# A change to a kernel

A Trainium2 kernel in raw Bass. Each change is traced through the code before it is run; then its result is given, and at the end why.

## The inputs

From the reference program:

~~~python
D_MODEL = 1024
BATCH = 1
SEQ = 256
DEPTH = 2
HEAD_DIM = 128
QBLOCK = 128
A_HEADS = 4
A_KV_RANK = 256
IDX_HEADS = 4
IDX_DIM = 64
DSA_TOPK = 256
B_HEADS = 4
CMP_LEN = 32
CMP_STRIDE = 16
SEL_BLOCK = 64
N_SEL = 8
WINDOW = 512
C_HEADS = 8
NUM_BUCKETS = 32
MAX_DISTANCE = 128
D_FF = 2816
N_EXPERTS = 8
TOP_K = 2
EXPERT_FF = 3584
RMS_EPS = 1e-6
NEG_BIG = -1e30
N_EVEN = (DEPTH + 1) // 2
N_ODD = DEPTH // 2
EVEN_SPLITS = (A_HEADS * HEAD_DIM, A_KV_RANK, IDX_HEADS * IDX_DIM, IDX_DIM, IDX_HEADS,
               B_HEADS * HEAD_DIM, 6 * HEAD_DIM, 3 * B_HEADS)
EVEN_IN = sum(EVEN_SPLITS)
MIX_EVEN = (A_HEADS + B_HEADS) * HEAD_DIM
MIX_ODD = C_HEADS * HEAD_DIM
kernel_name = 'hybrid_dsa_nsa_stickbreak_moe'
_drawn_inputs = setup_inputs
def setup_inputs(seed: int = 0) -> dict:
    key = jax.random.key(seed)
    ks = jax.random.split(key, 32)
    f32 = jnp.float32
    def nrm(k, shape, scale):
        return jax.random.normal(k, shape, f32) * scale
    def gain(k, shape):
        return 1.0 + 0.02 * jax.random.normal(k, shape, f32)
    hd = HEAD_DIM
    return {
        'x': nrm(ks[0], (BATCH, SEQ, D_MODEL), 1.0),
        'rel_bias': nrm(ks[1], (NUM_BUCKETS, A_HEADS + B_HEADS), 0.2),
        'ev_norm_mix': gain(ks[2], (N_EVEN, D_MODEL)),
        'ev_w_in': nrm(ks[3], (N_EVEN, D_MODEL, EVEN_IN), D_MODEL ** -0.5),
        'ev_kv_norm': gain(ks[4], (N_EVEN, A_KV_RANK)),
        'ev_w_uk': nrm(ks[5], (N_EVEN, A_KV_RANK, hd), A_KV_RANK ** -0.5),
        'ev_w_uv': nrm(ks[6], (N_EVEN, A_KV_RANK, hd), A_KV_RANK ** -0.5),
        'ev_cmp_pos': nrm(ks[7], (N_EVEN, 2, CMP_LEN, hd), 0.02),
        'ev_cmp_w1': nrm(ks[8], (N_EVEN, 2, CMP_LEN * hd, hd), (CMP_LEN * hd) ** -0.5),
        'ev_cmp_w2': nrm(ks[9], (N_EVEN, 2, hd, hd), hd ** -0.5),
        'ev_w_out': nrm(ks[10], (N_EVEN, MIX_EVEN, D_MODEL), MIX_EVEN ** -0.5),
        'ev_norm_ffn': gain(ks[11], (N_EVEN, D_MODEL)),
        'ev_w_gate': nrm(ks[12], (N_EVEN, D_MODEL, D_FF), D_MODEL ** -0.5),
        'ev_w_up': nrm(ks[13], (N_EVEN, D_MODEL, D_FF), D_MODEL ** -0.5),
        'ev_w_down': nrm(ks[14], (N_EVEN, D_FF, D_MODEL), D_FF ** -0.5),
        'od_norm_mix': gain(ks[15], (N_ODD, D_MODEL)),
        'od_w_qkv': nrm(ks[16], (N_ODD, D_MODEL, 3 * MIX_ODD), D_MODEL ** -0.5),
        'od_w_out': nrm(ks[17], (N_ODD, MIX_ODD, D_MODEL), MIX_ODD ** -0.5),
        'od_norm_ffn': gain(ks[18], (N_ODD, D_MODEL)),
        'od_w_router': nrm(ks[19], (N_ODD, D_MODEL, N_EXPERTS), D_MODEL ** -0.5),
        'od_w_gate': nrm(ks[20], (N_ODD, N_EXPERTS, D_MODEL, EXPERT_FF), D_MODEL ** -0.5),
        'od_w_up': nrm(ks[21], (N_ODD, N_EXPERTS, D_MODEL, EXPERT_FF), D_MODEL ** -0.5),
        'od_w_down': nrm(ks[22], (N_ODD, N_EXPERTS, EXPERT_FF, D_MODEL), EXPERT_FF ** -0.5),
        'final_norm': gain(ks[23], (D_MODEL,)),
    }
def setup_inputs(seed=0):
    import zlib
    import numpy as np
    out = dict(_drawn_inputs(seed))
    spreads = {}
    factors = {'ev_kv_norm': 8.0,
     'ev_cmp_pos': 4.459,
     'od_norm_ffn': 2.718,
     'final_norm': 8.401,
     'od_norm_mix': 3.641}
    for name, (base, spread) in spreads.items():
        noise = np.random.default_rng([zlib.crc32(name.encode()), seed]).standard_normal(out[name].shape)
        drawn = base * np.exp(spread * noise) if base else spread * noise
        out[name] = __import__('jax').numpy.asarray(drawn.astype(out[name].dtype))
    for name, factor in factors.items():
        out[name] = (out[name] * factor).astype(out[name].dtype)
    return out
~~~

## The kernel

This version passes the check below. Parts that the changes do not touch are left out, as marked.

~~~python
from contextlib import ExitStack
import numpy as np
import concourse.bass as bass
from concourse import mybir
F32 = mybir.dt.float32
F32R = mybir.dt.float32r
ALU = mybir.AluOpType
ACT = mybir.ActivationFunctionType
AX = mybir.AxisListType
P = 128
SEQ = 256
D = 1024
KD = D // P
T = SEQ // P
# ... lines 15 to 27 left out
NE = 8
EPS = 1e-6
NEG = -1e30
UNSEEN = -1e38
TAKEN = -3e38
# ... lines 33 to 91 left out
def build(nc, x_d, rel_bias, ev_norm_mix, ev_w_in, ev_kv_norm, ev_w_uk, ev_w_uv, ev_cmp_pos, ev_cmp_w1,
# ... lines 93 to 130 left out
    U_MOE = len(units)
# ... lines 132 to 134 left out
    U_END = U_MOE + NE * PER
# ... lines 136 to 143 left out
    def landed(n):
        if n < U_MOE:
            return landed_at[n]
        return slot_total[n % R] + 16 * len([m for m in range(U_MOE, n + 1) if m % R == n % R])
    def shape_of(n):
        if n < U_MOE:
            return units[n][1:]
        kind, c, _ = moe_order[(n - U_MOE) % PER]
        w = D if kind == "down" else MOE_CHUNKS[c][1]
        return UNIT // w, w
    def slot_of(n):
        return n % H if n < U_MOE else (n - U_MOE) % HM
    def frees_slot(n):
        if n < U_MOE:
            return n - H + 1
        if n >= U_MOE + HM:
# ... lines 160 to 162 left out
        return max(m for m in range(U_MOE) if slot_of(m) == slot_of(n)) + 1
    buckets_d = nc.inline_tensor(bucket_rows(), "bucket_rows").ap()
    diag_d = nc.dram_tensor("bias_by_distance", [CH, SEQ + P], F32).ap()
    with ExitStack() as ctx:
        def sb(name, shape, dt=F32):
            return ctx.enter_context(nc.sbuf_tensor(name, shape, dt))
# ... lines 169 to 174 left out
        work = sb("work", [P, 4, D])
# ... lines 176 to 186 left out
        xs_hi = nc.alloc_sbuf_tensor_at("xs_hi", [P, T, D], F32R, offset=arena_at)
        xs_lo = nc.alloc_sbuf_tensor_at("xs_lo", [P, T, D], F32R, offset=arena_at + 4 * KD * SEQ)
# ... lines 189 to 205 left out
        w2 = sb("w2", [P, 2, HD])
        pos_sb = sb("pos_sb", [CMP_LEN, 2, HD])
        posT = sb("posT", [P, 2, CMP_LEN])
        kv_gain = sb("kv_gain", [P, RANK])
        wr = sb("wr", [P, KD, NE])
        wr_hi = sb("wr_hi", [P, KD * NE + P], F32R)
        wr_lo = sb("wr_lo", [P, KD * NE + P], F32R)
        small = sb("small", [P, T, 16])
        gates = sb("gates", [P, T, 12])
        stat = sb("stat", [P, 8])
        hid = sb("hid", [NCP, 2 * HD])
        hidT = sb("hidT", [P, 2, NCP])
        ckT = sb("ckT", [P, NCP])
        cv = sb("cv", [NCP, HD])
        negmax = sb("negmax", [P, 2, 4])
        expsum = sb("expsum", [P, 2, 4])
        inv = sb("inv", [P, 2, 4])
        top8 = sb("top8", [P, 8])
        rlog = sb("rlog", [P, T, 16])
# ... lines 225 to 230 stand in the diff
        rpick = sb("rpick", [P, T, 16])
        rplace = sb("rplace", [P, T, 16])
        rcount = sb("rcount", [P, NE])
        most = sb("most", [1, 1])
        most_i = sb("most_i", [1, 1], mybir.dt.int32)
        iota = sb("iota", [P, P])
        before = sb("before", [P, P])
        place = sb("place", [P, T, P], F32R)
        placeT = sb("placeT", [P, SEQ], F32R)
        ones = sb("ones", [P, SEQ])
        root = sb("root", [P, 1])
        idle_sb = sb("idle_sb", [P, W], F32R)
        ps = ctx.enter_context(nc.psum_tensor("ps", [P, 8, W], F32))
        iqT = kv[:, 0:2 * SEQ].rearrange("p (b s) -> p b s", b=2)
        ikT = kv[:, 2 * SEQ:3 * SEQ]
        akT = kv[:, 3 * SEQ:4 * SEQ]
        skT = kv[:, 4 * SEQ:5 * SEQ]
        wkT = kv[:, 5 * SEQ:6 * SEQ]
        av = kv[:, 6 * SEQ:7 * SEQ].rearrange("p (t d) -> p t d", t=T)
# ... lines 250 to 253 left out
        def blk_part(part, j):
            first = (2 * part + j) * CMP_LEN * NCP
            return blk[:, first:first + CMP_LEN * NCP]
        def blk_window(part, j, place):
            first = ((2 * part + j) * CMP_LEN + place) * NCP
# ... lines 259 to 263 left out
        hankel = work[:, 2:4, :].rearrange("p a (b s) -> p (a b) s", s=SEQ)
# ... lines 265 to 276 left out
        xs_ready = sem("xs_ready")
# ... lines 278 to 339 left out
        router_max = sem("router_max")
        router_exp = sem("router_exp")
# ... lines 342 to 344 left out
        xs_hi_ready = sem("xs_hi_ready")
        xs_lo_ready = sem("xs_lo_ready")
        picks_ready = sem("picks_ready")
        places_done = sem("places_done")
        count_ready = sem("count_ready")
# ... lines 350 to 365 left out
        dve_chain = sem("dve_chain")
# ... lines 367 to 386 left out
        def logit_tile(b, n):
            return work[:, b % 2, :].rearrange("p (h s) -> p h s", h=4)[:, :, 0:n]
        def prob_tile(b, n):
            return work[:, 2 + b % 2, :].rearrange("p (h s) -> p h s", h=4)[:, :, 0:n]
# ... lines 391 to 412 left out
        def first_of(e):
            return U_MOE + e * PER
# ... lines 415 to 418 left out
        def dense_h(c):
            return hd if c % 2 else work[:, 2:4, :]
        def few(eng):
            eng.wait_ge(count_ready, 1)
            return eng.value_load(most_i[0:1, 0:1], min_val=0, max_val=SEQ) <= P
        @block.sync
        def _(sp):
# ... lines 426 to 442 left out
            for t in range(T):
                sp.wait_ge(out_ready, t + 1)
                sp.dma_start(out_d[0, P * t:P * t + P, :], work[:, t, :]).then_inc(out_stored, 16)
# ... lines 446 to 450 left out
        def _(pool):
# ... lines 452 to 454 left out
            pool.affine_select(out=ident[:], in_=ident[:], compare_op=ALU.not_equal, fill=1.0, base=0,
                               pattern=[[-1, P]], channel_multiplier=1).then_inc(ident_ready, 1)
            pool.wait_ge(flip_ready, 1)
            pool.affine_select(out=flip[:], in_=flip[:], compare_op=ALU.not_equal, fill=1.0, base=-(P - 1),
# ... lines 459 to 461 left out
            pool.memset(before[:], 1.0).then_inc(iota_ready, 1)
            pool.wait_ge(iota_ready, 2)
            pool.affine_select(out=before[:], in_=before[:], compare_op=ALU.is_gt, fill=0.0, base=0,
# ... lines 465 to 471 left out
            pool.affine_select(out=bias_kT[:], in_=bias_kT[:], compare_op=ALU.is_ge, fill=NEG, base=P,
                               pattern=[[0, 8], [-1, SEQ]], channel_multiplier=1).then_inc(bias_masked, 1)
            pool.wait_ge(gates_ready, 1)
            pool.affine_select(out=gates[:, 0, 0:BH], in_=gates[:, 0, 0:BH], compare_op=ALU.is_ge, fill=0.0,
                               base=-(CMP_LEN - 1), pattern=[[0, BH]], channel_multiplier=1)\
                .then_inc(gates_masked, 1)
            for i, t in enumerate((1, 0)):
                pool.wait_ge(idx_summed, i + 1)
                n = P * (t + 1)
                pool.affine_select(out=iscore[:, t, 0:n], in_=iscore[:, t, 0:n], compare_op=ALU.is_ge, fill=UNSEEN,
                                   base=P * t, pattern=[[-1, n]], channel_multiplier=1).then_inc(idx_masked, 1)
            pool.wait_ge(xs_ready, 2)
            pool.dma_start(gain[:, 0, :], row_to_all(gains[2])).then_inc(gain_loaded[2], 16)
            pool.wait_ge(xs_ready, 4)
            pool.dma_start(gain[:, 1, :], row_to_all(gains[3])).then_inc(gain_loaded[3], 16)
            pool.wait_ge(xs_ready, 6)
            pool.dma_start(gain[:, 0, :], row_to_all(gains[4])).then_inc(gain_loaded[4], 16)
            for b in range(NSTICK + 1):
                if b < NSTICK:
# ... lines 491 to 493 left out
                    pool.affine_select(out=lt, in_=lt, compare_op=ALU.is_gt, fill=1.0, base=0,
                                       pattern=[[0, 4], [-1, P]], channel_multiplier=1).then_inc(rest_masked, 1)
                if b:
# ... lines 497 to 499 left out
                    pool.affine_select(out=pt, in_=pt, compare_op=ALU.is_gt, fill=0.0, base=0,
                                       pattern=[[0, 4], [-1, P]], channel_multiplier=1).then_inc(stick_masked, 1)
        @block.scalar
        def _(act):
# ... lines 504 to 507 left out
            def split(n, e=None):
# ... lines 509 to 511 left out
                act.activation(unit(hi, n), unit(raw, n), ACT.Copy).then_inc(hi_ready, 1)
            def splits_to(n):
                while done[0] < n:
                    split(done[0])
                    done[0] += 1
            def norm_std(count, col=0, tile1=None):
                act.activation(root[:], root[:], ACT.Sqrt)
                if tile1 is not None:
                    for signal, value in tile1:
                        act.wait_ge(signal, value)
                    act.activation(work[:, 1, :], x[:, 1, :], ACT.Square, accum_out=stat[:, 1:2])\
# ... lines 523 to 525 left out
            def xT_high(i):
                for b in range(4):
                    act.wait_ge(xT_done, 4 * i + b + 1)
                    act.activation(xT_hi[:, 2 * b:2 * b + 2, :],
                                   ps[:, b, :].rearrange("p (k s) -> p k s", k=2), ACT.Copy)\
# ... lines 531 to 533 left out
            splits_to(1)
# ... lines 535 to 542 left out
            splits_to(2)
            act.wait_ge(diag_done, 1)
            act.activation(diag_sb[:], ps[0:CH, 7, 0:SEQ + P], ACT.Copy).then_inc(diag_copied, 1)
            splits_to(H)
            def projected(n, ahead=2):
                splits_to(n + ahead)
                act.wait_ge(units_used, n)
            projected(2)
            act.activation(iqT, score_psum(0, SEQ)[:, 0:2, :], ACT.Copy).then_inc(proj_copied, 1)
            act.activation(ikT, ps[:, 1, 0:SEQ], ACT.Copy).then_inc(proj_copied, 1)
            projected(4)
            act.activation(qT[:, 0:4, :], score_psum(2, SEQ), ACT.Copy).then_inc(proj_copied, 1)
            for a in range(4):
                act.wait_ge(bias_flipped, a + 1)
                act.activation(bias_kT[:, 2 * a:2 * a + 2, :], ps[:, 4 + a, :].rearrange("p (h s) -> p h s", h=2),
                               ACT.Copy).then_inc(bias_copied, 1)
            projected(6)
            act.activation(tok[:], ps[:, 4:6, :], ACT.Copy).then_inc(proj_copied, 1)
# ... lines 561 to 571 left out
            act.activation(qT[:, 4:8, :], score_psum(2, SEQ), ACT.Copy).then_inc(proj_copied, 1)
            act.wait_ge(latT_done, 1)
            act.activation(latT[:], ps[:, 4, :].rearrange("p (k s) -> p k s", k=2), ACT.Copy)\
                .then_inc(latT_copied, 1)
            projected(10, 1)
            act.activation(rawT, score_psum(0, SEQ)[:, 0:2, :], ACT.Copy).then_inc(proj_copied, 1)
            act.activation(kv[:, 4 * SEQ:6 * SEQ].rearrange("p (b s) -> p b s", b=2),
                           score_psum(0, SEQ)[:, 2:4, :], ACT.Copy).then_inc(proj_copied, 1)
            act.wait_ge(akv_done, 1)
            act.activation(akT, ps[:, 5, 0:SEQ], ACT.Copy).then_inc(akv_copied, 1)
            act.activation(av, ps[:, 5, SEQ:W].rearrange("p (t d) -> p t d", t=T), ACT.Copy).then_inc(akv_copied, 1)
            for j in range(2):
                act.wait_ge(blk_made, j + 1)
                act.activation(blk_part(0, j), work[:, 1, W * j:W * j + W], ACT.Copy).then_inc(blk_hi_ready, 1)
            splits_to(U_CMP + 3)
# ... lines 587 to 593 left out
            def copy_probT(b, n, bank):
                act.wait_ge(probT_done, b + 1)
                if n < P:
                    act.activation(probT[0:n, 0], ps[0:n, bank, :].rearrange("p (h q) -> p h q", h=4),
                                   ACT.Copy).then_inc(probT_copied, 1)
                else:
                    act.activation(probT[:, 0:n // P], ps[:, bank:bank + n // P, :].rearrange("p t (h q) -> p t h q", h=4),
                                   ACT.Copy).then_inc(probT_copied, 1)
            def heads_hi(g, heads, t, bank):
                act.activation(xT_hi[:, heads, P * t:P * t + P], ps[:, bank, :].rearrange("p (h q) -> p h q", h=4),
                               ACT.Copy).then_inc(oT_hi_ready, 1)
            exps(0)
            exps(1)
            splits_to(U_CMP + 4)
            for b in range(NBATCH):
                copy_probT(b, keys(b), 4)
                if b == 3:
                    act.wait_ge(ckv_done, 1)
                    act.activation(ckT[:, 0:NCMP], ps[:, 7, 0:NCMP], ACT.Copy).then_inc(ckv_copied, 1)
                    act.activation(cv[0:NCMP, :], ps[0:NCMP, 7, HD:2 * HD], ACT.Copy).then_inc(ckv_copied, 1)
# ... lines 614 to 622 left out
                if b < 3:
                    splits_to(U_CMP + 5 + b)
                if b == 2:
                    act.wait_ge(hidT_done, 1)
                    act.activation(hidT[:], ps[:, 7, 2 * HD:2 * HD + 2 * NCP].rearrange("p (j n) -> p j n", j=2),
                                   ACT.Copy).then_inc(hidT_copied, 1)
            splits_to(U_FFN + H - 1)
            def ffn(chunks, first):
                ends = bounds(chunks)
                total = len(ffn_order(chunks))
                def to(n):
                    splits_to(first + min(n, total))
                def hT_high(c, t):
                    w = chunks[c][1]
                    act.wait_ge(hT_done, T * c + t + 1)
                    act.activation(hT_hi[:, 0:w // P, P * t:P * t + P],
                                   ps[:, 7, 0:w].rearrange("p (j q) -> p j q", q=P), ACT.Copy)\
                        .then_inc(hT_hi_ready, 1)
                for c, (g_end, u_end, d_end) in enumerate(ends):
# ... lines 642 to 644 left out
                    for t in range(T):
# ... lines 646 to 648 left out
                        act.activation(work[:, 0, W * t:W * t + w], ps[:, 4 + (4 * c + t) % 3, 0:w], ACT.Silu)\
# ... lines 650 to 659 left out
            splits_to(U_QKV + H)
# ... lines 661 to 671 left out
            for g in range(6):
                if g >= 4:
                    sigmoids(g - 4)
                splits_to(U_QKV + 2 * g + 4)
                act.wait_ge(units_used, U_QKV + 2 * g + 2)
                if g < 2:
                    act.activation(qT[:, 4 * g:4 * g + 4, :], score_psum(2 * g, SEQ), ACT.Copy, scale=SCALE)\
                        .then_inc(proj_copied, 1)
                elif g < 4:
                    act.activation(bias_kT[:, 4 * g - 8:4 * g - 4, :], score_psum(2 * g, SEQ), ACT.Copy)\
                        .then_inc(proj_copied, 1)
                else:
                    act.activation(v1[:, :, W * (g - 4):W * (g - 4) + W], ps[:, 2 * g - 8:2 * g - 6, :], ACT.Copy)\
                        .then_inc(proj_copied, 1)
            splits_to(U_WO[1] + H)
            for b in range(NSTICK):
                t, g = STICK[b]
                copy_probT(NBATCH + b, P * (t + 1), 0)
                if b + 2 < NSTICK:
                    sigmoids(b + 2)
                act.wait_ge(pv_done, NBATCH + b + 1)
                heads_hi(4 + b, slice(4 * g, 4 * g + 4), t, 2 + b % 2)
# ... lines 694 to 708 stand in the diff
                    act.wait_ge(gathered, 2 * e + b + 1)
                    act.activation(xg_hi[:, 4 * b:4 * b + 4, :], ps[:, 4 + b, :].rearrange("p (k s) -> p k s", k=4),
                                   ACT.Copy).then_inc(xg_hi_ready, 1)
            def y_high(e):
                act.wait_ge(units_used, first_of(e + 1))
                act.activation(y_hi, ps[:, 0:2, :].rearrange("p a n -> p (a n)"), ACT.Copy).then_inc(y_hi_ready, 1)
            def silu(e, c):
                w = MOE_CHUNKS[c][1]
                act.wait_ge(units_used, first_of(e) + UP_AT[c])
                if e or c:
                    act.wait_ge(g_h_done, NCH * e + c)
                act.activation(work[:, 0, 0:w], ps[:, 4:4 + w // W, :].rearrange("p a n -> p (a n)"), ACT.Silu)\
                    .then_inc(g_silu_done, 1)
            def g_hT_high(e, s):
                act.wait_ge(g_hT_done, NSUB * e + s + 1)
                act.activation(hT_hi[:, :, hT_slot(NSUB * e + s)], ps[:, 7, :].rearrange("p (j q) -> p j q", q=P),
                               ACT.Copy).then_inc(g_hT_hi_ready, 1)
            fits = few(act)
            with act.If(fits):
                done[0] = U_MOE + HM
                gathered_high(0)
                for e in range(NE):
                    def used(k):
                        splits_to(min(first_of(e) + k + 3, U_END))
# ... lines 733 to 743 left out
                    act.activation(placeT[:], ps[:, 6, 0:SEQ], ACT.Copy).then_inc(placeT_ready, 1)
# ... lines 745 to 760 left out
                splits_to(U_END)
                y_high(NE - 1)
                act.wait_ge(scatter_added, 4 * NE - 2)
            with act.Else():
                def dense_pair(i, stop):
                    done = [HM]
                    def used(k):
                        while done[0] < min(k + 3, stop):
                            split(U_MOE + done[0], i)
                            done[0] += 1
                    for ep in range(2):
                        for c, (_, w) in enumerate(MOE_CHUNKS):
# ... lines 773 to 775 left out
                            for t in range(T):
                                act.activation(work[:, t, 0:w], ps[:, 4 + 2 * t:4 + 2 * t + w // W, :].rearrange(
                                    "p a n -> p (a n)"), ACT.Silu).then_inc(silu_done, 1)
                            for cd in ([c - 1] if c else []) + ([c] if c == NCH - 1 else []):
                                for b, s in enumerate(SUBS[cd]):
                                    used(PER * ep + DOWN_AT[cd] + 2 * b)
                                    act.wait_ge(hT_done, at(F_T + NSUB * ep + s + 1, i, 2 * NSUB))
                                    for t in range(T):
                                        ins = act.activation(hT_hi[:, :, P * t:P * t + P],
                                                             ps[:, 4 + t, :].rearrange("p (j q) -> p j q", q=P),
                                                             ACT.Copy)
# ... lines 787 to 794 left out
        def _(dve):
            chain = [0]
            def link(ins):
                chain[0] += 1
                ins.then_inc(dve_chain, 1)
                dve.wait_ge(dve_chain, chain[0])
            done = [0]
            def split(n, e=None):
                dve.wait_ge(hi_ready, at(n + 1, e, PAIR))
                dve.tensor_tensor(unit(lo, n), unit(raw, n), unit(hi, n).bitcast(F32), ALU.subtract)\
                    .then_inc(lo_ready, 1)
            def splits_to(n):
                while done[0] < n:
                    split(done[0])
                    done[0] += 1
            def rms(i, src, width, col, vcount):
                link(dve.tensor_tensor_reduce(work[:, 0, 0:width], src, src, 1.0, 0.0, ALU.mult, ALU.add,
                                              stat[:, col:col + 1]))
                dve.wait_ge(squares_done, i + 1)
                dve.tensor_scalar(stat[:, col:col + 2], stat[:, col:col + 2], 1.0 / width, EPS, ALU.mult, ALU.add)\
                    .then_inc(var_ready, 1)
                dve.wait_ge(std_ready, vcount)
                link(dve.reciprocal(stat[:, col + 2:col + 4], stat[:, col + 2:col + 4]))
            def norm(i, vcount):
                rms(i, x[:, 0, :], D, 0, vcount)
                dve.wait_ge(gain_loaded[i], 16)
                for t in range(T):
                    dve.scalar_tensor_tensor(out=work[:, t, :], in0=x[:, t, :], scalar=stat[:, 2 + t:3 + t],
                                             in1=gain[:, i % 2, :], op0=ALU.mult, op1=ALU.mult)\
                        .then_inc(xs_ready if i < 4 else out_ready, 1)
            def xT_low(i):
                for b in range(4):
                    dve.wait_ge(xT_hi_ready, 4 * i + b + 1)
                    dst = xT_lo[:, 2 * b:2 * b + 2, :]
                    dve.tensor_tensor(dst, ps[:, b, :].rearrange("p (k s) -> p k s", k=2),
# ... lines 830 to 835 stand in the diff
            dve.memset(ones[:], 1.0).then_inc(ones_ready, 1)
            dve.wait_ge(x_loaded, 16)
            norm(0, 1)
            splits_to(1)
            xT_low(0)
            splits_to(4)
            dve.wait_ge(proj_copied, 2)
            link(dve.tensor_copy(small[:], ps[:, 1, SEQ:SEQ + 32].rearrange("p (t n) -> p t n", t=T)))
            dve.tensor_scalar(small[:, :, 0:4], small[:, :, 0:4], 0.5, None, ALU.mult).then_inc(small_copied, 1)
            dve.wait_ge(pos_done, 1)
            dve.tensor_copy(posT[:], ps[:, 6, 0:2 * CMP_LEN].rearrange("p (j l) -> p j l", j=2)).then_inc(pos_copied, 1)
            splits_to(8)
            dve.wait_ge(proj_copied, 4)
            dve.wait_ge(xT_done, 4)
            for t in range(T):
                link(dve.tensor_tensor_reduce(work[:, 1, RANK * t:RANK * t + RANK], tok[:, t, 0:RANK],
                                              tok[:, t, 0:RANK], 1.0, 0.0, ALU.mult, ALU.add, stat[:, 4 + t:5 + t]))
            dve.tensor_scalar(stat[:, 4:6], stat[:, 4:6], 1.0 / RANK, EPS, ALU.mult, ALU.add).then_inc(var_ready, 1)
            def index_sum(i, t):
# ... lines 855 to 858 left out
                link(dve.tensor_scalar(dst, sc[:, 0, :], small[:, t, 0:1], None, ALU.mult))
                for h in range(1, 4):
                    ins = dve.scalar_tensor_tensor(out=dst, in0=sc[:, 2 * (h % 2) + h // 2, :],
                                                   scalar=small[:, t, h:h + 1], in1=dst, op0=ALU.mult, op1=ALU.add)
                    if h < 3:
                        link(ins)
                ins.then_inc(idx_summed, 1)
            def top_keys(i, t):
# ... lines 867 to 869 left out
                for r in range(TOPK // 8):
                    link(dve.max(top8[:], src))
                    link(dve.match_replace(topw[:, 0:n], top8[:], src, TAKEN))
                    src = topw[:, 0:n]
                link(dve.tensor_tensor(iscore[:, t, 0:n], topw[:, 0:n], iscore[:, t, 0:n], ALU.is_equal))
# ... lines 875 to 877 left out
            link(dve.reciprocal(stat[:, 6:8], stat[:, 6:8]))
            dve.wait_ge(small_loaded, 16 * 6)
            for t in range(T):
                dve.scalar_tensor_tensor(out=tok[:, t, 0:RANK], in0=tok[:, t, 0:RANK], scalar=stat[:, 6 + t:7 + t],
                                         in1=kv_gain[:], op0=ALU.mult, op1=ALU.mult).then_inc(lat_ready, 1)
            splits_to(10)
# ... lines 884 to 889 left out
            for j in range(2):
                both = work[:, 1, W * j:W * j + W].rearrange("p (l n) -> p l n", n=NCP)
                src = rawT[:, j, :].rearrange("p (n l) -> p l n", l=half)
                dve.memset(both[:, :, NCMP:NCP], 0.0)
                for a in range(2):
                    ins = dve.tensor_tensor(both[:, half * a:half * a + half, 0:NCMP], src[:, :, a:a + NCMP],
                                            posT[:, j, half * a:half * a + half].unsqueeze(2)
                                            .broadcast_to([P, half, NCMP]), ALU.add)
                ins.then_inc(blk_made, 1)
            for j in range(2):
                dve.wait_ge(blk_hi_ready, j + 1)
                dve.tensor_tensor(blk_part(1, j), work[:, 1, W * j:W * j + W], blk_part(0, j).bitcast(F32),
                                  ALU.subtract).then_inc(blk_ready, 1)
            splits_to(U_CMP + 3)
            def gelu():
                dve.wait_ge(units_used, U_CMP + 4)
                link(dve.tensor_copy(hid[:], ps[0:NCP, 7, 0:2 * HD]))
                link(dve.tensor_tensor(hid2, hid[:], hid[:], ALU.mult))
                link(dve.tensor_scalar(hid2, hid2, 0.044715, 1.0, ALU.mult, ALU.add))
                dve.tensor_tensor(hid2, hid2, hid[:], ALU.mult).then_inc(gelu_arg, 1)
                dve.wait_ge(gelu_exp, 1)
                link(dve.tensor_scalar(hid3, hid3, 1.0, None, ALU.add))
                link(dve.reciprocal(hid3, hid3))
                dve.tensor_tensor(hid[:], hid[:], hid3, ALU.mult).then_inc(hid_ready, 1)
            def logits(b):
# ... lines 915 to 918 left out
                link(dve.scalar_tensor_tensor(out=lt, in0=score_psum(2 * (b % 2), n), scalar=SCALE, in1=key_bias(b),
                                              op0=ALU.mult, op1=ALU.add))
                if kind == "dsa":
                    out_of = iscore[:, t, 0:n].unsqueeze(1).broadcast_to([P, 4, n])
                    link(dve.scalar_tensor_tensor(out=lt, in0=out_of, scalar=NEG, in1=lt, op0=ALU.mult, op1=ALU.add))
                dve.tensor_reduce(negmax[:, b % 2, :], lt, AX.X, ALU.max, negate=True).then_inc(logits_ready, 1)
            def normalise(b):
# ... lines 926 to 929 left out
                link(dve.reciprocal(iv, expsum[:, b % 2, :]))
                if kind != "dsa":
                    br = ("cmp", "sel", "win").index(kind)
                    link(dve.tensor_tensor(iv, iv, gates[:, t, 4 * br:4 * br + 4], ALU.mult))
                pt = prob_tile(b, n)
                dve.tensor_tensor(pt, pt, iv.unsqueeze(2).broadcast_to([P, 4, n]), ALU.mult)\
                    .then_inc(probs_ready, 1)
            def heads_lo(i, heads, t, bank):
                dve.wait_ge(oT_hi_ready, i + 1)
                dve.tensor_tensor(xT_lo[:, heads, P * t:P * t + P], ps[:, bank, :].rearrange("p (h q) -> p h q", h=4),
                                  xT_hi[:, heads, P * t:P * t + P].bitcast(F32), ALU.subtract).then_inc(oT_ready, 1)
# ... lines 941 to 945 left out
            splits_to(U_CMP + 4)
            for b in range(NBATCH):
# ... lines 948 to 956 left out
                if b < 3:
                    splits_to(U_CMP + 5 + b)
            def add_out(layer):
                for n in range(2):
                    splits_to(min(U_WO[layer] + 2 * n + 4, U_MOE))
                    dve.wait_ge(units_used, U_WO[layer] + 2 * n + 2)
                    for t in (1, 0):
                        xs = x[:, t, W * n:W * n + W]
                        ins = dve.tensor_tensor(xs, xs, ps[:, out_bank(layer, t, n), :], ALU.add)
                        if (t, n) == (1, 1):
                            ins.then_inc(x_added, 1)
                        else:
                            link(ins)
            add_out(0)
            splits_to(U_FFN + H - 1)
            norm(1, 3)
            xT_low(1)
            def ffn(chunks, first):
                ends = bounds(chunks)
                total = len(ffn_order(chunks))
                def to(n):
                    splits_to(first + min(n, total))
                def hT_low(c, t):
                    w = chunks[c][1]
                    dve.wait_ge(hT_hi_ready, T * c + t + 1)
                    dve.tensor_tensor(hT_lo[:, 0:w // P, P * t:P * t + P],
                                      ps[:, 7, 0:w].rearrange("p (j q) -> p j q", q=P),
                                      hT_hi[:, 0:w // P, P * t:P * t + P].bitcast(F32), ALU.subtract)\
                        .then_inc(hT_ready, 1)
                for c, (g_end, u_end, d_end) in enumerate(ends):
# ... lines 987 to 992 left out
                    for t in range(T):
# ... lines 994 to 997 left out
                        dve.tensor_tensor(work[:, 1, W * t:W * t + w], work[:, 0, W * t:W * t + w],
                                          ps[:, 4 + (4 * c + 2 + t) % 3, 0:w], ALU.mult).then_inc(h_done, 1)
# ... lines 1000 to 1004 left out
                for t in (1, 0):
                    for n in range(2):
                        xs = x[:, t, W * n:W * n + W]
                        ins = dve.tensor_tensor(xs, xs, ps[:, 2 * t + n, :], ALU.add)
# ... lines 1009 to 1013 left out
            splits_to(U_QKV + H - 1)
            norm(2, 4)
            xT_low(2)
            def sticks(b):
# ... lines 1018 to 1024 left out
                for h in range(4):
                    ins = dve.tensor_tensor_scan(pt[:, h, 0:n - 1][:, ::-1], lt[:, h, 1:n][:, ::-1],
                                                 ones[:, 0:n - 1], 1.0, ALU.mult, ALU.mult)
                link(ins)
                dve.wait_ge(beta_ready, b + 1)
                dve.tensor_tensor(pt, beta, pt, ALU.mult).then_inc(sticks_done, 1)
            splits_to(U_QKV + 10)
            sticks(0)
            splits_to(U_QKV + 12)
            sticks(1)
            splits_to(U_WO[1] + H)
            for b in range(NSTICK):
                if b and b + 1 < NSTICK:
                    sticks(b + 1)
                t, g = STICK[b]
                heads_lo(4 + b, slice(4 * g, 4 * g + 4), t, 2 + b % 2)
            add_out(1)
            norm(3, 5)
            dve.wait_ge(wr_hi_ready, 1)
# ... lines 1044 to 1077 stand in the diff
                                            ALU.is_equal, ALU.mult)
                ins.then_inc(place_ready, 1)
            def gathered_low(e):
                for b in range(2):
                    dve.wait_ge(xg_hi_ready, 2 * e + b + 1)
                    dst = slice(4 * b, 4 * b + 4)
                    dve.tensor_tensor(xg_lo[:, dst, :], ps[:, 4 + b, :].rearrange("p (k s) -> p k s", k=4),
                                      xg_hi[:, dst, :].bitcast(F32), ALU.subtract).then_inc(xg_ready, 1)
            def y_low(e):
                dve.wait_ge(y_hi_ready, e + 1)
                dve.tensor_tensor(y_lo, ps[:, 0:2, :].rearrange("p a n -> p (a n)"), y_hi.bitcast(F32), ALU.subtract)\
                    .then_inc(y_ready, 1)
            def add_scattered(i, e):
                dve.wait_ge(scattered, 4 * e + i + 1)
                t = scatter_tile(i, e)
                xs = x[:, t, W * (i % 2):W * (i % 2) + W]
                dve.scalar_tensor_tensor(out=xs, in0=ps[:, scatter_bank(i, e), :], scalar=rgate[:, t, e:e + 1],
                                         in1=xs, op0=ALU.mult, op1=ALU.add).then_inc(scatter_added, 1)
            def multiply(e, c):
                w = MOE_CHUNKS[c][1]
                dve.wait_ge(units_used, first_of(e) + UP_AT[c] + KD * w // UNIT)
                dve.wait_ge(g_silu_done, NCH * e + c + 1)
                if e or c:
                    dve.wait_ge(g_hT_done, NSUB * e + SUBS[c][0])
                dve.tensor_tensor(work[:, 1, 0:w], work[:, 0, 0:w],
                                  ps[:, 2:2 + w // W, :].rearrange("p a n -> p (a n)"), ALU.mult).then_inc(g_h_done, 1)
            def g_hT_low(e, s):
                dve.wait_ge(g_hT_hi_ready, NSUB * e + s + 1)
                dst = hT_slot(NSUB * e + s)
                dve.tensor_tensor(hT_lo[:, :, dst], ps[:, 7, :].rearrange("p (j q) -> p j q", q=P),
# ... lines 1108 to 1113 stand in the diff
                done[0] = U_MOE + HM
                gathered_low(0)
                for e in range(NE):
                    def used(k):
                        splits_to(min(first_of(e) + k + 2, U_END))
                    if e:
                        used(0)
                        y_low(e - 1)
                    used(GATE_AT[1])
                    multiply(e, 0)
                    if e:
                        add_scattered(0, e - 1)
                    used(GATE_AT[1] + 2)
                    g_hT_low(e, 0)
                    if e:
                        add_scattered(1, e - 1)
                    used(UP_AT[1])
                    if e:
                        add_scattered(2, e - 1)
# ... lines 1133 to 1159 left out
                splits_to(U_END)
# ... lines 1161 to 1164 left out
            with dve.Else():
                def dense_pair(i, stop):
                    done = [HM]
                    def used(k):
                        while done[0] < min(k + 2, stop):
                            split(U_MOE + done[0], i)
                            done[0] += 1
                    for ep in range(2):
                        for c, (_, w) in enumerate(MOE_CHUNKS):
# ... lines 1174 to 1177 left out
                            for t in range(T):
                                dve.tensor_tensor(dense_h(c)[:, t, 0:w], work[:, t, 0:w],
                                                  ps[:, 4 + 2 * t:4 + 2 * t + w // W, :].rearrange("p a n -> p (a n)"),
                                                  ALU.mult).then_inc(h_done, 1)
                            for cd in ([c - 1] if c else []) + ([c] if c == NCH - 1 else []):
                                for b, s in enumerate(SUBS[cd]):
                                    used(PER * ep + DOWN_AT[cd] + 2 * b)
                                    dve.wait_ge(hT_hi_ready, at(F_T + NSUB * ep + s + 1, i, 2 * NSUB))
                                    for t in range(T):
                                        ins = dve.tensor_tensor(hT_lo[:, :, P * t:P * t + P],
                                                                ps[:, 4 + t, :].rearrange("p (j q) -> p j q", q=P),
                                                                hT_hi[:, :, P * t:P * t + P].bitcast(F32),
                                                                ALU.subtract)
# ... lines 1191 to 1193 left out
                        for t in range(T):
                            gate = rgate[:, t, 2 * i + ep:2 * i + ep + 1] if isinstance(i, int) \
                                else rgate[:, t, bass.ds(i * 2 + ep, 1)]
                            for m in range(2):
                                xs = x[:, t, W * m:W * m + W]
                                ins = dve.scalar_tensor_tensor(out=xs, in0=ps[:, 2 * t + m, :], scalar=gate, in1=xs,
                                                               op0=ALU.mult, op1=ALU.add)
# ... lines 1201 to 1208 left out
        def _(pe):
# ... lines 1210 to 1248 left out
            def transpose_x(i):
                for t in range(T):
                    pe.wait_ge(xs_ready, 2 * i + t + 1)
                    for b in range(4):
                        for k in range(2):
                            o = k * SEQ + t * P
                            ins = pe.transpose(ps[:, b, o:o + P], work[:, t, P * (2 * b + k):P * (2 * b + k) + P], ident[:])
# ... lines 1256 to 1259 left out
            def keep_busy(count, bank):
                for _ in range(count):
                    pe.matmul(ps[:, bank, :], idle_sb[:, 0:P], idle_sb[:], start=True, stop=True)
            pe.wait_ge(idle_ready, 1)
            keep_busy(24, 6)
# ... lines 1265 to 1317 left out
            def compress(i):
                if i == 0:
                    keep_busy(12, 6)
# ... lines 1321 to 1377 left out
            for b in range(NBATCH):
                kind, t = BATCH[b]
                n, g = keys(b), GROUP[b]
                if b == 2:
                    keep_busy(8, 5)
# ... lines 1383 to 1393 left out
                if b in (1, 4):
                    keep_busy(7, 6 + g % 2)
# ... lines 1396 to 1413 left out
            keep_busy(15, 5)
            transpose_x(1)
            def ffn(chunks, first):
# ... lines 1417 to 1443 left out
                def transpose_h(c, t):
# ... lines 1445 to 1450 left out
                    for j in range(nj):
                        ins = pe.transpose(ps[:, 7, P * j:P * j + P], work[:, 1, W * t + j:W * t + w:nj], ident[:])
# ... lines 1453 to 1481 left out
            keep_busy(38, 5)
# ... lines 1483 to 1525 left out
                                        skip_group_check=True)
                ins.then_inc(pv_done, 1)
            project_out(1, 2, 1)
            for u in range(3):
                project_out(1, u, 0)
            for t in (1, 0):
                project_out(1, 3, t)
            keep_busy(15, 3)
            transpose_x(3)
            pe.wait_ge(wr_ready, 1)
            for k in range(KD):
                if k % 4 == 0:
                    features(3, k // 4)
                window = slice(NE * k, NE * k + P)
                ins = three(ps[:, 4, 0:SEQ], wr_hi[:, window], wr_lo[:, window], xT_hi[:, k, :], xT_lo[:, k, :],
                            k == 0, k == KD - 1)
            ins.then_inc(logitT_done, 1)
            pe.wait_ge(logitT_copied, 1)
            for t in range(T):
# ... lines 1545 to 1552 stand in the diff
            pe.matmul(ps[:, 4, 24:32], before[:], pk[1], start=True, stop=False)
# ... lines 1554 to 1563 stand in the diff
                    out = ps[:, 4 + k // 4, P * (k % 4):P * (k % 4) + P]
                    for t in range(T):
                        for part in (xs_hi, xs_lo):
                            ins = pe.matmul(out, part[:, t, P * k:P * k + P], place[:, t, :], start=(t == 0 and part is xs_hi),
                                            stop=(t == T - 1 and part is xs_lo))
                    if k % 4 == 3:
                        ins.then_inc(gathered, 1)
            def scatter(i, e):
                if i == 0:
                    pe.wait_ge(y_ready, e + 1)
                    pe.wait_ge(placeT_ready, e + 1)
                elif e < NE - 1:
                    pe.wait_ge(scatter_added, 4 * e + i)
                cols = slice(W * (i % 2), W * (i % 2) + W)
                t = scatter_tile(i, e)
                to_tok = placeT[:, P * t:P * t + P]
                out = ps[:, scatter_bank(i, e), :]
                pe.matmul(out, to_tok, y_hi[:, cols], start=True, stop=False)
                pe.matmul(out, to_tok, y_lo[:, cols], start=False, stop=True).then_inc(scattered, 1)
# ... lines 1583 to 1614 left out
                    for jj in range(2):
                        j = 2 * (q % 2) + jj
                        for m in range(2):
                            cols = slice(W * m, W * m + W)
                            ins = three(ps[:, m, :], hT_hi[:, j, rows], hT_lo[:, j, rows], wh[:, jj, cols],
                                        wl[:, jj, cols], s == 0 and j == 0, s == NSUB - 1 and j == 3)
                    ins.then_inc(units_used, 1)
            def g_transpose_h(e, s, c):
                pe.wait_ge(g_h_done, NCH * e + c + 1)
                if NSUB * e + s:
                    pe.wait_ge(g_hT_ready, NSUB * e + s)
                f = W * (s - SUBS[c][0])
                for j in range(4):
                    ins = pe.transpose(ps[:, 7, P * j:P * j + P], work[:, 1, f + j:f + W:4], ident[:])
                ins.then_inc(g_hT_done, 1)
            def transpose_place(e):
                if e:
                    pe.wait_ge(scatter_added, 4 * e)
                for t in range(T):
# ... lines 1634 to 1640 stand in the diff
                    pe.wait_ge(xg_ready, 2 * e + 2)
                    gate(e, 0, 0, 1)
                    up(e, 0, 0, 1)
                    if e:
                        scatter(0, e - 1)
                    gate(e, 1, 0, 1)
                    g_transpose_h(e, 0, 0)
                    if e:
                        scatter(1, e - 1)
                    gate(e, 1, 2, 3)
                    if e:
                        scatter(2, e - 1)
                    up(e, 1, 0, 1)
                    if e:
                        scatter(3, e - 1)
                    up(e, 1, 2, 3)
                    down(e, 0, 0, 1)
                    transpose_place(e)
                    gate(e, 2, 0, 1)
# ... lines 1660 to 1676 left out
                keep_busy(9, 6)
# ... lines 1678 to 1750 left out
~~~

## The check

Each version is built for the chip and then run in the instruction-level simulator with its race detector on. The run must end, and the outputs must be finite and agree with the reference within bounds. A version can fail by a data race, a semaphore race, a deadlock, NaN or inf, wrong values, a read of memory that it has not written, or a refusal by the build. The simulator fills memory that was never written with NaN and refuses most reads of bytes that still belong to an earlier tile.

## Change 1, to the kernel above

~~~diff
--- before.py
+++ after.py
@@ -225,6 +225,7 @@
         rsel = sb("rsel", [P, T, 16])
         rexp = sb("rexp", [P, T, NE])
         rtop = sb("rtop", [P, T, 8])
+        rtop8 = sb("rtop8", [P, T, 8])
         rneg = sb("rneg", [P, T])
         rsum = sb("rsum", [P, T])
         rgate = sb("rgate", [P, T, 16])
@@ -694,15 +695,17 @@
             splits_to(U_MOE)
             norm_std(5, tile1=[(x_added, 3)])
             act.activation(wr_hi[:, 0:KD * NE], wr[:].rearrange("p k e -> p (k e)"), ACT.Copy).then_inc(wr_hi_ready, 1)
+            for t in range(T):
+                act.wait_ge(xs_ready, 6 + t + 1)
+                act.activation(xs_hi[:, t], work[:, t, :], ACT.Copy).then_inc(xs_hi_ready, 1)
             xT_high(3)
             act.activation(root[:], root[:], ACT.Exp)
-            splits_to(U_MOE + 1)
             act.wait_ge(logitT_done, 1)
             act.activation(rlogT, ps[0:NE, 4, 0:SEQ], ACT.Copy).then_inc(logitT_copied, 1)
+            splits_to(U_MOE + 1)
+            act.wait_ge(router_max, 1)
             for t in range(T):
-                act.wait_ge(router_max, t + 1)
                 act.activation(rexp[:, t], rlog[:, t, 0:NE], ACT.Exp, bias=rneg[:, t:t + 1]).then_inc(router_exp, 1)
-                act.activation(xs_hi[:, t], work[:, t, :], ACT.Copy).then_inc(xs_hi_ready, 1)
             splits_to(U_MOE + HM)
             def gathered_high(e):
                 for b in range(2):
@@ -830,6 +833,8 @@
                                       xT_hi[:, 2 * b:2 * b + 2, :].bitcast(F32), ALU.subtract).then_inc(xT_ready, 1)
             dve.memset(idle_sb[:].bitcast(F32), 0.0).then_inc(idle_ready, 1)
             dve.memset(root[:], 1.0)
+            for part, fill in ((rlog, TAKEN), (rtop, TAKEN), (rgate, 0.0), (rpick, 0.0), (rplace, 0.0)):
+                dve.memset(part[:], fill)
             for part in (wr_hi, wr_lo):
                 dve.memset(part[:, KD * NE:].bitcast(F32), 0.0)
             dve.memset(blk[:, 4 * CMP_LEN * NCP:].bitcast(F32), 0.0)
@@ -1044,34 +1049,26 @@
             dve.tensor_tensor(wr_lo[:, 0:KD * NE], wr[:].rearrange("p k e -> p (k e)"),
                               wr_hi[:, 0:KD * NE].bitcast(F32), ALU.subtract).then_inc(wr_ready, 1)
             xT_low(3)
-            link(dve.memset(rlog[:], TAKEN))
-            link(dve.memset(placeT[:].bitcast(F32), 0.0))
-            link(dve.memset(rtop[:], TAKEN))
-            link(dve.memset(rgate[:], 0.0))
-            link(dve.memset(rpick[:], 0.0))
-            link(dve.memset(rplace[:], 0.0))
-            splits_to(U_MOE + 1)
+            def xs_low(t):
+                dve.wait_ge(xs_hi_ready, t + 1)
+                dve.tensor_tensor(xs_lo[:, t], work[:, t, :], xs_hi[:, t].bitcast(F32), ALU.subtract)\
+                    .then_inc(xs_lo_ready, 1)
+            xs_low(0)
             dve.wait_ge(logit_done, 1)
+            link(dve.tensor_copy(rlog[:, :, 0:NE], ps[:, 4, SEQ:SEQ + T * NE].rearrange("p (t e) -> p t e", t=T)))
             for t in range(T):
-                link(dve.tensor_copy(rlog[:, t, 0:NE], ps[:, 4, SEQ + NE * t:SEQ + NE * t + NE]))
-                link(dve.max(top8[:], rlog[:, t]))
-                link(dve.tensor_copy(rtop[:, t, 0:2], top8[:, 0:2]))
-                dve.tensor_scalar(rneg[:, t:t + 1], top8[:, 0:1], -1.0, None, ALU.mult).then_inc(router_max, 1)
-                link(dve.match_replace(rsel[:, t], rtop[:, t], rlog[:, t], UNSEEN))
-                link(dve.tensor_tensor(rpick[:, t, 0:NE], rsel[:, t, 0:NE], rlog[:, t, 0:NE], ALU.not_equal))
-                dve.wait_ge(router_exp, t + 1)
-                gt = rgate[:, t, 0:NE]
-                link(dve.tensor_tensor(gt, rexp[:, t], rpick[:, t, 0:NE], ALU.mult))
-                link(dve.tensor_reduce(rsum[:, t:t + 1], gt, AX.X, ALU.add))
-                link(dve.reciprocal(rsum[:, t:t + 1], rsum[:, t:t + 1]))
-                dve.tensor_scalar(gt, gt, rsum[:, t:t + 1], None, ALU.mult).then_inc(picks_ready, 1)
-            dve.wait_ge(xs_hi_ready, T)
-            dve.tensor_tensor(xs_lo[:], work[:, 0:T, :], xs_hi[:].bitcast(F32), ALU.subtract).then_inc(xs_lo_ready, 1)
+                ins = dve.max(rtop8[:, t], rlog[:, t])
+            link(ins)
+            link(dve.tensor_copy(rtop[:, :, 0:2], rtop8[:, :, 0:2]))
+            for t in range(T):
+                ins = dve.match_replace(rsel[:, t], rtop[:, t], rlog[:, t], UNSEEN)
+            link(ins)
+            dve.tensor_tensor(rpick[:, :, 0:NE], rsel[:, :, 0:NE], rlog[:, :, 0:NE], ALU.not_equal)\
+                .then_inc(picks_ready, 1)
+            dve.tensor_scalar(rneg[:], rtop8[:, :, 0], -1.0, None, ALU.mult).then_inc(router_max, 1)
+            xs_low(1)
             dve.wait_ge(places_done, 1)
             link(dve.tensor_copy(rplace[:, :, 0:NE], ps[:, 4, 16:32].rearrange("p (t e) -> p t e", t=T)))
-            link(dve.tensor_copy(rcount[:], ps[:, 4, 32:40]))
-            link(dve.tensor_reduce(most[:], rcount[0:1, :], AX.X, ALU.max))
-            dve.tensor_copy(most_i[:], most[:]).then_inc(count_ready, 1)
             def make_place(e):
                 for t in range(T):
                     ins = dve.tensor_scalar(place[:, t, :], iota[:], rplace[:, t, e:e + 1], rpick[:, t, e:e + 1],
@@ -1108,6 +1105,16 @@
                                   hT_hi[:, :, dst].bitcast(F32), ALU.subtract).then_inc(g_hT_ready, 1)
             dve.wait_ge(iota_ready, 3)
             make_place(0)
+            link(dve.tensor_copy(rcount[:], ps[:, 4, 32:40]))
+            link(dve.tensor_reduce(most[:], rcount[0:1, :], AX.X, ALU.max))
+            dve.tensor_copy(most_i[:], most[:]).then_inc(count_ready, 1)
+            splits_to(U_MOE + 1)
+            dve.wait_ge(router_exp, T)
+            gt = rgate[:, :, 0:NE]
+            link(dve.tensor_tensor(gt, rexp[:], rpick[:, :, 0:NE], ALU.mult))
+            link(dve.tensor_reduce(rsum[:], gt, AX.X, ALU.add))
+            link(dve.reciprocal(rsum[:], rsum[:]))
+            link(dve.tensor_tensor(gt, gt, rsum[:].unsqueeze(2).broadcast_to([P, T, NE]), ALU.mult))
             splits_to(U_MOE + HM)
             fits = few(dve)
             with dve.If(fits):
@@ -1545,8 +1552,8 @@
                 first = SEQ + NE * t
                 ins = pe.transpose(ps[:, 4, first:first + NE], rlogT[:, P * t:P * t + P], ident[0:NE, 0:NE])
             ins.then_inc(logit_done, 1)
-            keep_busy(14, 5)
-            pe.wait_ge(picks_ready, 2)
+            keep_busy(7, 5)
+            pe.wait_ge(picks_ready, 1)
             pe.wait_ge(iota_ready, 3)
             pk = [rpick[:, t, 0:NE] for t in range(T)]
             pe.matmul(ps[:, 4, 16:24], before[:], pk[0], start=True, stop=True)
@@ -1554,10 +1561,11 @@
             pe.matmul(ps[:, 4, 24:32], ones[:, 0:P], pk[0], start=False, stop=True)
             pe.matmul(ps[:, 4, 32:40], ones[:, 0:P], pk[0], start=True, stop=False)
             pe.matmul(ps[:, 4, 32:40], ones[:, 0:P], pk[1], start=False, stop=True).then_inc(places_done, 1)
+            keep_busy(5, 5)
             def gather(e):
                 pe.wait_ge(place_ready, e + 1)
                 if e == 0:
-                    pe.wait_ge(xs_lo_ready, 1)
+                    pe.wait_ge(xs_lo_ready, T)
                 else:
                     pe.wait_ge(g_silu_done, NCH * e)
                 for k in range(KD):
@@ -1634,7 +1642,7 @@
                     ins = pe.transpose(ps[:, 6, P * t:P * t + P], place[:, t, :].bitcast(F32), ident[:])
                 ins.then_inc(placeT_done, 1)
             gather(0)
-            keep_busy(22, 7)
+            keep_busy(8, 7)
             fits = few(pe)
             with pe.If(fits):
                 for e in range(NE):
~~~

### Trace

1. The hunks, in order.
 a. New buffer `rtop8`, [P,T,8] F32, 64 bytes per partition.
 b. ACT: two `xs_hi` copies move up before `xT_high(3)`, now behind `xs_ready` 7 and 8. `splits_to(U_MOE + 1)` moves after the `rlogT` copy. There is one wait for `router_max`, value 1, before both exps.
 c. DVE start: unlinked memsets of `rlog`, `rtop`, `rgate`, `rpick`, `rplace`. The `placeT` memset disappears.
 d. DVE router: `xs_low(0)`, `xs_low(1)`, max, replace and pick batched over T. `picks_ready` and `router_max` rise once each, `xs_lo_ready` twice. The `rcount`/`most`/`most_i` chain leaves its old place.
 e. DVE after `make_place(0)`: the `rcount` chain (PSUM bank 4, columns 32:40), one split, then the batched gates.
 f. PE: `picks_ready` wait is 1, `keep_busy` counts are 7, 5 (new, bank 5) and 8, and gather(0) waits for `xs_lo_ready` T.

2. `rtop8`. Written by `dve.max(rtop8[:, t], rlog[:, t])` for t=0,1 in disjoint slices. Then `link(ins)` waits for the second, and the VectorE queue is strict FIFO. Readers are the `rtop` copy and `rneg`, both after the link. All 8 columns of each t are written before a read.

3. `xs_hi` moved up. norm(3) raises `xs_ready` to 7 and 8 (norms 0 to 2 gave 6). ACT waits for 6+t+1 = 7, then 8, so `work[:, t, :]` is complete. Do the arena bytes have other live readers at that point? The arena's contents are in left-out lines. All attention and output projection precede `x_added`, hence norm(3). The home of `rlogT` is not printed, so overlap with it cannot be tested. What overwrites `work` later? The MoE silu runs behind `units_used`, which follows gather(0), which waits for `xs_lo_ready` 2. Both reads of `work` are then finished.

4. Deadlock. DVE: norm(3), wait `wr_hi_ready`, `xT_low(3)`, `xs_low(0)` wait for 1, `logit_done`. ACT: `wr_hi`, both `xs_hi` copies, `xT_high(3)`, `logitT_copied`, split, wait `router_max` 1. DVE raises `router_max` before `xs_low(1)`, whose wait of 2 was met long ago. DVE waits for `places_done`, which PE raises after `picks_ready` 1. The later DVE wait for `router_exp` 2 is met by ACT before its long `splits_to(U_MOE + HM)`. DVE's split needs the matching `hi_ready`, which ACT raises before its `router_max` wait. No printed cycle; the interior of ACT's split is left out.

5. Early memsets. Each target has its own `sb` allocation. Later writers on DVE come after many links on the same in-order queue. The padding columns 8:16 of `rlog` keep TAKEN and columns 2:8 of `rtop` keep TAKEN, so the max and replace see what they saw before. The removed `placeT` memset: `act.activation(placeT[:], ps[:, 6, 0:SEQ], ACT.Copy)` writes the whole [P, SEQ] before scatter waits for `placeT_ready`. Nothing printed reads it unwritten.

6. Router arithmetic. PSUM source `SEQ:SEQ + T * NE` is 256:272, viewed as t,e; t=1 starts at 264, which matches `first = SEQ + NE * t`. `rneg[:]` is [P,2] from a stride-8 view. `rpick` carries `picks_ready`, and DVE reads it again only after `places_done`, which PE raises after waiting for that increment. The gate multiply takes an [P,2,8] broadcast of `rsum` after a linked reciprocal. The values are the former ones, and one PSUM input per instruction is respected.

7. Bank 4 before the gather. ACT reads 0:SEQ before `logitT_copied`. DVE reads 256:272 before `picks_ready`, and PE writes 16:40 after that wait. `keep_busy(5, 5)` writes bank 5 only, and gather later writes bank 5 on the same engine, in order. These accesses are ordered.

8. The moved `rcount` read. DVE order is now: wait `places_done`, copy `rplace` from columns 16:32 with a link, wait `iota_ready` 3, `make_place(0)` ending in `ins.then_inc(place_ready, 1)`, and only then `link(dve.tensor_copy(rcount[:], ps[:, 4, 32:40]))`. What may PE do by then? After `places_done` it runs five idle matmuls on bank 5 and enters gather(0): `pe.wait_ge(place_ready, e + 1)`, i.e. 1, and `pe.wait_ge(xs_lo_ready, T)`, i.e. 2. DVE issues `xs_low(1)` before `places_done` is waited on, so both values are reached before the `rcount` copy finishes, and neither depends on it.

9. What gather(0) writes. For k=0, `out = ps[:, 4 + k // 4, P * (k % 4):...]` is `ps[:, 4, 0:128]`, with start=True on t=0 and `xs_hi`. It covers columns 32:40, all 128 partitions. So PE writes exactly the bytes DVE still has to read. Does any wait stand between? The e=0 branch has only the two waits quoted. `few(pe)` waits for `count_ready` but comes after `gather(0)` and `keep_busy(8, 7)`. Before the change, the `rcount` copy was linked ahead of `make_place(0)`, so `place_ready` also covered that read; the move takes this cover away.

10. Size of the fault. The read is issued right behind the last place instruction, just when `place_ready` releases PE. Even at disjoint columns, the Trainium skill's PSUM page says a TensorE write beside a VectorE read in one bank and quadrant is a collision. Here the columns also overlap. If the matmul lands first, `rcount` holds feature sums and the branch count is meaningless. That is a consequence of the race, not a separate earlier failure.

11. Remaining place: the gates after `count_ready`. `rgate` is linked before the later `splits_to` and before `add_scattered` on the same engine. Consistent.

12. Weighing. The waits and the other moved reads close. What stays open is the DVE read of `ps[:, 4, 32:40]` against gather(0)'s writes to bank 4, first that of `ps[:, 4, 0:128]`, unordered on every schedule, since no printed semaphore runs from the read to the write. It is met before any branch is taken or output stored. The forecast is that the race detector reports a PSUM data race on bank 4.

Verdict before the run: it fails with a data race (chance of passing: 4 in 100).

### Result

The version failed with a data race.

~~~text
PsumBankConflict: PSUM bank conflict (core 0): PE WRITE(ps) and the earlier DVE READ(ps) both use PSUM bank 4, partitions 0-31, and nothing orders them: the earlier instruction is DVE instruction #309 and engine PE is only synchronized with DVE instructions through #308.
Prior Instruction I-4226 : DVE TensorCopy out=[dt.float32@rcount_set:[[8, 128], [1, 8]]] in=[dt.float32@ps_set+2080:[[4096, 128], [1, 8]]]  update:S[dve_chain]++1
Current Instruction I-8894 :  PE Matmult wait:S[xs_lo_ready]>=2 out=[dt.float32@ps_set+2048:[[4096, 128], [1, 128]]] in=[dt.float32r@place_set:[[256, 128], [1, 128]], dt.float32r@xs_hi_53_set:[[2048, 128], [1, 128]]] start_tensor_calc=True stop_tensor_calc=False tile_size=(128, 128) tile_position=(0, 0) 
~~~

## Trying a fix

Steps 8 and 9 already found this fault. DVE instruction #309 is the `rcount` copy, reading PSUM at byte 2080, bank 4 column 32; PE's write at byte 2048 is gather(0)'s first matmul. PE is synchronized through #308 only. Copying `rcount` before `make_place(0)` lets `place_ready` cover the read again.

~~~diff
--- before.py
+++ after.py
@@ -1070,4 +1070,5 @@
             dve.wait_ge(places_done, 1)
             link(dve.tensor_copy(rplace[:, :, 0:NE], ps[:, 4, 16:32].rearrange("p (t e) -> p t e", t=T)))
+            link(dve.tensor_copy(rcount[:], ps[:, 4, 32:40]))
             def make_place(e):
                 for t in range(T):
@@ -1106,5 +1107,4 @@
             dve.wait_ge(iota_ready, 3)
             make_place(0)
-            link(dve.tensor_copy(rcount[:], ps[:, 4, 32:40]))
             link(dve.tensor_reduce(most[:], rcount[0:1, :], AX.X, ALU.max))
             dve.tensor_copy(most_i[:], most[:]).then_inc(count_ready, 1)
~~~

The PSUM read now completes, through its link, before `make_place(0)` raises `place_ready`, which gather(0) awaits. The reduction and `most_i` stay behind it and read only SBUF. No semaphore count or space total changes. What remains is a fault hidden behind the first one: the arena bytes of the earlier `xs_hi` copies, the unprinted home of `rlogT`, or a later stage. The printed waits for the other moves close, so a pass is likely. Chance of passing: 89 in 100.

The patched version passed the check.

The run confirms that one linked `rcount` copy ahead of `make_place(0)` cures the race; the patched version was not run on a chip. The reduction and `most_i` stay behind it, so the change gives up only the copy's later place. No other printed place needs mending. The first try's "byte 2080" and "byte 2048" are element offsets: a partition step of `[4096, 128]` is 8 banks of 512 fp32 elements, and 2080 is 4·512+32.

## Why change 1 failed

The deciding rule, in the message and in the Trainium skill's page "PSUM — Partial Sum Buffer", is that two engines on one bank and quadrant must be ordered. In the original kernel the linked read of columns 32:40 preceded the increment of `place_ready`.

A chip is exposed too: the page describes a collision as error 1004 with wrong read data, and here the matmul could also overwrite the counts first.

The trace in hindsight. The forecast before the first run was right. Step 9 decided it, and step 8 set up the order; the message confirms the pair, the bank and the wait for `xs_lo_ready` at 2. Step 3 (the arena and `rlogT`) and step 4 (the inside of ACT's split) rested partly on left-out lines. The patched version keeps the early `xs_hi` copies, the early memsets, the dropped `placeT` memset and the batched gates, so the check accepts them together. The trace named no second fault, and none showed.

To carry over. When a PSUM read is moved behind the instruction whose semaphore releases TensorE, list every bank TensorE writes after that wait and confirm that a wait ahead of each such write still covers the moved read, by bank and quadrant and not only by column.
